# A change to a kernel

A Trainium2 kernel in Tile for eight cores. Each change is traced through the code before it is run; then its result is given, and at the end why.

## The inputs

From the reference program:

~~~python
D_MODEL = 1024
BATCH = 1
SEQ = 512
DEPTH = 2
N_MIXERS = 4
RMS_EPS = 1e-6
LN_EPS = 1e-5
SSD_EXPAND = 2
SSD_D_INNER = SSD_EXPAND * D_MODEL
SSD_HEAD_DIM = 64
SSD_N_HEADS = SSD_D_INNER // SSD_HEAD_DIM
SSD_N_GROUPS = 8
SSD_HEADS_PER_GROUP = SSD_N_HEADS // SSD_N_GROUPS
SSD_D_STATE = 128
SSD_CONV = 4
SSD_CHUNK = 128
SSD_BC_DIM = SSD_N_GROUPS * SSD_D_STATE
SSD_CONV_DIM = SSD_D_INNER + 2 * SSD_BC_DIM
SSD_IN_DIM = SSD_D_INNER + SSD_CONV_DIM + SSD_N_HEADS
CONF_WIDTH = D_MODEL
CONF_KERNEL = 31
LRU_WIDTH = 1280
LRU_BLOCK = 256
LRU_N_BLOCKS = LRU_WIDTH // LRU_BLOCK
LRU_CONV = 4
LRU_C = 8.0
SGU_CHUNK = 128
SGU_FFN = 4 * D_MODEL
SGU_HALF = SGU_FFN // 2
SGU_GROUPS = 8
SGU_GROUP_DIM = SGU_HALF // SGU_GROUPS
FFN_HIDDEN = 2816
FFN_CONV = 3
kernel_name = 'hybrid_interleaved_ssd_conformer_rglru_gmlp'
_first_inputs = setup_float32
_narrow_inputs = setup_float32
~~~

The reference program's inputs, by name, type and shape, before any split over the cores:

~~~text
x: bfloat16 [1, 512, 1024]
norm_mix: bfloat16 [2, 1024]
norm_ffn: bfloat16 [2, 1024]
norm_final: bfloat16 [1024]
a_in_proj: bfloat16 [1, 1024, 6176]
a_conv_w: bfloat16 [1, 4, 4096]
a_conv_b: bfloat16 [1, 4096]
a_dt_bias: bfloat16 [1, 32]
a_log: bfloat16 [1, 32]
a_d_skip: bfloat16 [1, 32]
a_norm: bfloat16 [1, 2048]
a_out_proj: bfloat16 [1, 2048, 1024]
b_pw1_w: bfloat16 [1, 1024, 2048]
b_pw1_b: bfloat16 [1, 2048]
b_dw_w: bfloat16 [1, 31, 1024]
b_dw_b: bfloat16 [1, 1024]
b_ln_g: bfloat16 [1, 1024]
b_ln_b: bfloat16 [1, 1024]
b_pw2_w: bfloat16 [1, 1024, 1024]
b_pw2_b: bfloat16 [1, 1024]
c_in_w: bfloat16 [0, 1024, 2560]
c_in_b: bfloat16 [0, 2560]
c_conv_w: bfloat16 [0, 4, 1280]
c_conv_b: bfloat16 [0, 1280]
c_ga_w: bfloat16 [0, 5, 256, 256]
c_ga_b: bfloat16 [0, 5, 256]
c_gx_w: bfloat16 [0, 5, 256, 256]
c_gx_b: bfloat16 [0, 5, 256]
c_lambda: bfloat16 [0, 1280]
c_out_w: bfloat16 [0, 1280, 1024]
c_out_b: bfloat16 [0, 1024]
d_in_w: bfloat16 [0, 1024, 4096]
d_in_b: bfloat16 [0, 4096]
d_ln_g: bfloat16 [0, 2048]
d_ln_b: bfloat16 [0, 2048]
d_sp_w: bfloat16 [0, 8, 128, 128]
d_sp_b: bfloat16 [0, 8, 128]
d_out_w: bfloat16 [0, 2048, 1024]
d_out_b: bfloat16 [0, 1024]
f_up_w: bfloat16 [2, 1024, 5632]
f_conv_w: bfloat16 [2, 3, 5632]
f_conv_b: bfloat16 [2, 5632]
f_down_w: bfloat16 [2, 2816, 1024]
~~~

## The kernel

This version passes the check below.

~~~python
from concourse import mybir
import concourse.bass as bass
A = mybir.AluOpType
F = mybir.ActivationFunctionType
MESH = ("core_a", "core_b", "hbm")
def input_shard_spec():
    return {
        "a_out_proj": (None, MESH, None),
        "f_down_w": (None, MESH, None),
        "a_dt_bias": (None, MESH),
        "a_log": (None, MESH),
        "a_d_skip": (None, MESH),
        "a_norm": (None, MESH),
        "b_dw_w": (None, None, MESH),
        "b_dw_b": (None, MESH),
    }
def kernel(tc, ins, outs):
    nc = tc.nc
    bf, f32 = mybir.dt.bfloat16, mybir.dt.float32
    V, S, G, T = nc.vector, nc.scalar, nc.gpsimd, nc.tensor
    ds = bass.ds
    out = outs[0]
    GRP = [list(range(8))]
    W = 256
    x = ins["x"][0]
    pid = nc.partition_id()
    with tc.sbuf_pool(name="wp", bufs=1) as wp, tc.sbuf_pool(name="tp", bufs=2) as tp, \
            tc.psum_pool(name="pm", bufs=7) as pm, tc.psum_pool(name="pk", bufs=1) as pk, tc.manual_schedule():
        def wt(name, shape, dt=bf, tag=None):
            return wp.tile(shape, dt, name=name, tag=tag or name)
        def mm_ps():
            return pm.tile([128, 512], f32, name="mm")
        def sm_ps():
            return pm.tile([128, 512], f32, name="mm")
        def tr_ps():
            return pm.tile([128, 1024], bf, name="mm")
        def bc(ap, shape):
            return ap.to_broadcast(shape)
        xall = wt("xall", [128, 4, 1024], tag="shA")
        xt = [xall[:, i, :] for i in range(4)]
        xo = wt("xo", [64, 1024])
        nm_nat = wt("nm_nat", [10, 128])
        gbc = wt("gbc", [128, 1024])
        cv_nat = wt("cv_nat", [5, 512])
        p_nat = wt("p_nat", [83, 128])
        f_nat = wt("f_nat", [16, 352])
        al = wt("al", [128, 4])
        dtb = wt("dtb", [128, 4])
        dk = wt("dk", [128, 4])
        w_x = wt("w_x", [128, 8, 256], tag="shB0")
        w_b = wt("w_b", [128, 8, 128])
        w_c = wt("w_c", [128, 8, 128])
        w_z = wt("w_z", [128, 8, 256], tag="shB1")
        w_dt = wt("w_dt", [128, 8, 4])
        w_o = wt("w_o", [128, 2, 1024])
        w_up = [[wt(f"w_up0{v}", [128, 8, 352]) for v in range(2)], None]
        w_dn = [wt("w_dn0", [128, 3, 1024]), None]
        w_p2 = wt("w_p2", [128, 8, 1024])
        ident = wt("ident", [128, 128])
        identf = wt("identf", [32, 32], f32)
        ones = wt("ones", [128, 512])
        onesf = wt("onesf", [32, 128], f32)
        oinv = wt("oinv", [128, 128])
        epsc = wt("epsc", [32, 2], f32)
        U = wt("U", [128, 128])
        mneg = wt("mneg", [128, 128])
        mhalf = wt("mhalf", [128, 4], f32)
        V.memset(ones[:], 1.0)
        G.affine_select(out=ident[:], in_=ones[:, 0:128], pattern=[[-1, 128]], compare_op=A.is_equal,
                        fill=0.0, base=0, channel_multiplier=1)
        V.memset(p_nat[:], 0.0)
        V.memset(onesf[:], 1.0)
        V.memset(mhalf[:], -0.5)
        G.affine_select(out=U[:], in_=ones[:, 0:128], pattern=[[1, 128]], compare_op=A.is_ge,
                        fill=0.0, base=0, channel_multiplier=-1)
        V.memset(oinv[:], 1.0 / 1024.0)
        V.memset(epsc[:, 0:1], 1e-6)
        V.memset(epsc[:, 1:2], 1e-5)
        Q = nc.sync
        ip = ins["a_in_proj"][0]
        cw, cb_ = ins["a_conv_w"][0], ins["a_conv_b"]
        def wload(q, dst, src, c0, n):
            return q.dma_start(out=dst, in_=src[:, ds(c0, n)].rearrange("(t p) c -> p t c", p=128))
        for i in range(4):
            Q.dma_start(out=xt[i], in_=x[128 * i:128 * i + 128, :])
            if i == 1:
                wload(Q, w_x[:], ip, pid * 256 + 2048, 256)
        S.dma_start(out=gbc[:], in_=ins["norm_mix"][0].partition_broadcast(128))
        G.dma_start(out=dtb[:], in_=ins["a_dt_bias"][0].partition_broadcast(128))
        G.dma_start(out=al[:], in_=ins["a_log"][0].partition_broadcast(128))
        G.dma_start(out=cv_nat[0:4, 256:384], in_=cw[:, ds(pid * 128 + 2048, 128)])
        G.dma_start(out=cv_nat[0:4, 384:512], in_=cw[:, ds(pid * 128 + 3072, 128)])
        G.dma_start(out=cv_nat[0:4, 0:256], in_=cw[:, ds(pid * 256, 256)])
        wload(Q, w_dt[:], ip, pid * 4 + 6144, 4)
        Q.dma_start(out=cv_nat[4:5, 0:256], in_=cb_[:, ds(pid * 256, 256)])
        Q.dma_start(out=cv_nat[4:5, 256:384], in_=cb_[:, ds(pid * 128 + 2048, 128)])
        Q.dma_start(out=cv_nat[4:5, 384:512], in_=cb_[:, ds(pid * 128 + 3072, 128)])
        wload(Q, w_b[:], ip, pid * 128 + 4096, 128)
        wload(Q, w_c[:], ip, pid * 128 + 5120, 128)
        wload(Q, w_z[:], ip, pid * 256, 256)
        Q.dma_start(out=dk[:], in_=ins["a_d_skip"][0].partition_broadcast(128))
        Q.dma_start(out=nm_nat[0:8, :], in_=ins["norm_mix"][1].rearrange("(t p) -> t p", p=128))
        Q.dma_start(out=nm_nat[8:10, :], in_=ins["a_norm"][0].rearrange("(r p) -> r p", p=128))
        Q.dma_start(out=w_o[:], in_=ins["a_out_proj"][0].rearrange("(t p) c -> p t c", p=128))
        for b in range(2):
            Q.dma_start(out=xo[32 * b:32 * b + 32, :], in_=x[ds(pid * 32 + 256 * b, 32), :])
        def fcol(l, v, k):
            return 6 * v + 3 * l + k if k < 3 else 12 + 2 * v + l
        def ffn_loads(l):
            fu, fd = ins["f_up_w"][l], ins["f_down_w"][l]
            for v in range(2):
                wload(Q, w_up[l][v][:], fu, pid * 352 + 2816 * v, 352)
            Q.dma_start(out=w_dn[l][:, 0:2, :], in_=fd[0:256, :].rearrange("(t p) c -> p t c", p=128))
            Q.dma_start(out=w_dn[l][0:96, 2, :], in_=fd[256:352, :])
        for v in range(2):
            for l in range(2):
                Q.dma_start(out=f_nat[6 * v + 3 * l:6 * v + 3 * l + 3, :], in_=ins["f_conv_w"][l][:, ds(pid * 352 + 2816 * v, 352)])
            Q.dma_start(out=f_nat[12 + 2 * v:14 + 2 * v, :], in_=ins["f_conv_b"][:, ds(pid * 352 + 2816 * v, 352)])
        Q.dma_start(out=p_nat[0:16, :], in_=ins["norm_ffn"].rearrange("l (t p) -> (l t) p", p=128))
        Q.dma_start(out=p_nat[16:24, :], in_=ins["norm_final"].rearrange("(t p) -> t p", p=128))
        Q.dma_start(out=p_nat[24:32, :], in_=ins["b_pw2_b"][0].rearrange("(t p) -> t p", p=128))
        Q.dma_start(out=p_nat[32:40, :], in_=ins["b_ln_g"][0].rearrange("(t p) -> t p", p=128))
        Q.dma_start(out=p_nat[40:48, :], in_=ins["b_ln_b"][0].rearrange("(t p) -> t p", p=128))
        Q.dma_start(out=p_nat[48:50, :], in_=ins["b_pw1_b"][0].rearrange("(v c) -> v c", v=2)[:, ds(pid * 128, 128)])
        Q.dma_start(out=p_nat[50:81, :], in_=ins["b_dw_w"][0])
        Q.dma_start(out=p_nat[82:83, :], in_=ins["b_dw_b"][:, :])
        ffn_loads(0)
        Q.dma_start(out=w_p2[:], in_=ins["b_pw2_w"][0].rearrange("(t p) c -> p t c", p=128))
        NE = 9
        ex = {}
        for b in range(2):
            for hf in range(2):
                ex["ys", b, hf] = wt(f"r_ys{b}{hf}", [128, 8, 128])
            ex["sq", b] = wt(f"r_sq{b}", [128, 8, 32])
            ex["r1", b] = wt(f"r_r1{b}", [128, 8, 32], f32)
            for hf in range(2):
                ex["u1", b, hf] = wt(f"r_u1{b}{hf}", [128, 8, 128])
            for hf in range(2):
                ex["f1", b, hf] = wt(f"r_f1{b}{hf}", [128, 8, 128])
            for hf in range(2):
                ex["u2", b, hf] = wt(f"r_u2{b}{hf}", [128, 8, 128])
            ex["cf", b] = wt(f"r_cf{b}", [128, 8, 32])
        bufs = list(ex.values())
        for b in range(2):
            for hf in range(2):
                ex["u3", b, hf] = ex["u1", b, hf]
                ex["f2", b, hf] = ex["f1", b, hf]
                ex["o", b, hf] = ex["u2", b, hf]
            ex["r2", b] = ex["r1", b]
            ex["r3", b] = ex["r1", b]
        keys = list(ex)
        with tc.collective(replica_groups=GRP, shared_outs=[t_[:] for t_ in bufs], sems=len(keys)) as cc:
            sem = {k: cc.sems[i] for i, k in enumerate(keys)}
            def ag(key, src):
                n = cc.remote_dma_broadcast_einops(ex[key][:], src, remote_sem=sem[key], repeat="R p f -> S p R f")
                cc.wait_inc(sem[key], n, acquire=[ex[key][:]])
            def a2a(key, src):
                o = ex[key][:]
                n = cc.remote_dma_broadcast_einops(o, src, remote_sem=sem[key], rearrange="R p S f -> S p R f")
                cc.wait_inc(sem[key], n, acquire=[ex[key][:]])
            def a2a_half(key, half, src):
                a2a(key + (half,), src[:, :, 4 * half:4 * half + 4, :].rearrange("p s d e -> p s (d e)"))
            keep = pk.tile([128, 512], f32, name="keep")
            def warm(n):
                for _ in range(n):
                    T.matmul(keep[:], lhsT=ident[:], rhs=ones[:], start=True, stop=True)
            def run(main, plan):
                for i, _ in enumerate(main):
                    for g_ in plan.get(i, ()):
                        next(g_)
            def sums(p, lhs):
                for i, l_ in enumerate(lhs):
                    T.matmul(p[0:32, 0:1], lhsT=l_, rhs=ones[:, 0:1], start=(i == 0), stop=(i == len(lhs) - 1))
            def rstd_diag(p, scale, eps):
                v = tp.tile([32, 1], f32, name="rv")
                S.activation(v[:], p[0:32, 0:1], F.Identity, bias=epsc[0:32, (1 if eps == 1e-5 else 0):(2 if eps == 1e-5 else 1)], scale=scale)
                r = tp.tile([32, 1], f32, name="rr")
                G.tensor_tensor(r[:], v[:], mhalf[0:32, 0:1], A.pow)
                d_ = tp.tile([32, 32], f32, name="rd")
                G.tensor_scalar(d_[:], identf[:], r[:], None, A.mult)
                return d_
            def spread(p, d_):
                T.matmul(p[:, 32:64], lhsT=onesf[:], rhs=d_[:], start=True, stop=True)
                return p[:, 32:64]
            def k8(t_):
                return t_.rearrange("p (k e) -> p k e", k=8)
            def norm_late_steps(b, gcol, ukey, rkey, after=None, add=None, between=None):
                u = tp.tile([128, 8, 32], bf, name="nu")
                sq = tp.tile([128, 8, 32], bf, name="nsq")
                for hf in range(2):
                    ks = slice(4 * hf, 4 * hf + 4)
                    add(hf, ks)
                    V.tensor_tensor(u[:, ks], h[b][:, ks], bc(gcol[:, ks].unsqueeze(2), [128, 4, 32]), A.mult)
                    ag((ukey, b, hf), u[:, ks].rearrange("p k e -> p (k e)"))
                    S.activation(sq[:, ks], h[b][:, ks], F.Square)
                yield
                p = sm_ps()
                sums(p, [sq[:, k, :] for k in range(8)])
                d_ = rstd_diag(p, 1.0 / 1024.0, 1e-6)
                if after:
                    after()
                yield
                r = spread(p, d_)
                rs = tp.tile([128, 32], f32, name="nrs")
                V.tensor_copy(rs[:], r)
                ag((rkey, b), rs[:])
                yield
            def reduce_half(key, b, hf):
                p = sm_ps()
                rc = ex[key, b, hf]
                for r in range(8):
                    T.matmul(p[:, 0:128], lhsT=ident[:], rhs=rc[:, r, :], start=(r == 0), stop=(r == 7))
                return p[:, 0:128].rearrange("p (k e) -> p k e", k=4)
            def uview(key, b):
                vs = [ex[key, b, hf][:].rearrange("p r (k e) -> p r k e", k=4) for hf in range(2)]
                return lambda k: vs[k // 4][:, :, k % 4, :]
            def resid_steps(key, b, gcol, ukey, rkey, after):
                def add(hf, ks):
                    V.tensor_tensor(h[b][:, ks], reduce_half(key, b, hf), h[b][:, ks], A.add)
                yield from norm_late_steps(b, gcol, ukey, rkey, after, add)
            rsy = {}
            def ssd_rstd_steps(b):
                q = sm_ps()
                sums(q, [ex["sq", b][:, i, :] for i in range(8)])
                d_ = rstd_diag(q, 1.0 / 2048.0, 1e-6)
                yield
                r = spread(q, d_)
                rsy[b] = tp.tile([128, 32], f32, name="rsy")
                V.tensor_copy(rsy[b][:], r)
                yield
            def ssd_resid_steps(b):
                p = [reduce_half("ys", b, hf) for hf in range(2)]
                yield
                def add(hf, ks):
                    yt2 = tp.tile([128, 4, 32], f32, name="yt2")
                    V.tensor_tensor(yt2[:], p[hf], bc(rsy[b][:].unsqueeze(1), [128, 4, 32]), A.mult)
                    V.tensor_tensor(h[b][:, ks], h[b][:, ks], yt2[:], A.add)
                yield from norm_late_steps(b, g_ffn[0], "u1", "r1", None, add)
            S.preload_act_table_set("natural_log_exp_and_others")
            u0 = [wt(f"u0{b}", [128, 8, 256]) for b in range(2)]
            ss0 = [wt(f"ss0{b}", [128, 2], f32) for b in range(2)]
            r0 = [wt(f"r0{b}", [128, 2], f32) for b in range(2)]
            r0h = [wt(f"r0h{b}", [128, 4]) for b in range(2)]
            Rb = [wt(f"Rb{b}", [128, 256], f32, tag=f"gx{b}") for b in range(2)]
            junk = wt("junk", [128, 1024], tag="snd0")
            xg = [wt(f"xg{i}", [128, 1024], tag=t_) for i, t_ in enumerate(("fdg0", "fdg1", "fr0", "fr1"))]
            def sumsq(i):
                b, a_ = i // 2, ss0[i // 2][:, i % 2:i % 2 + 1]
                S.activation(junk[:], xt[i], F.Square, accum_out=a_)
            def rstd0(b):
                v0 = tp.tile([128, 2], f32, name="v0")
                V.tensor_scalar(v0[:], ss0[b][:], 1.0 / 1024.0, 1e-6, A.mult, A.add)
                G.tensor_tensor(r0[b][:], v0[:], mhalf[:, 0:2], A.pow)
            def rsplit0(b):
                V.tensor_copy(r0h[b][:, 0:2], r0[b][:])
                V.tensor_tensor(r0h[b][:, 2:4], r0[b][:], r0h[b][:, 0:2], A.subtract)
            def rspread0(b):
                p = sm_ps()
                for i in range(2):
                    for q in range(2):
                        T.matmul(p[:, 128 * i:128 * i + 128], lhsT=bc(r0h[b][:, 2 * q + i:2 * q + i + 1], [128, 128]), rhs=ident[:],
                                 start=(q == 0), stop=(q == 1))
                S.activation(Rb[b][:], p[:, 0:256], F.Copy)
            def norm0(b):
                G.tensor_tensor(u0[b][:], u0[b][:], bc(Rb[b][:].unsqueeze(1), [128, 8, 256]), A.mult)
            def scale_g(i):
                V.tensor_tensor(xg[i][:], xt[i], gbc[:], A.mult)
            def xpose(i):
                t2_ = [tr_ps(), tr_ps()]
                for k in range(8):
                    T.transpose(t2_[k // 4][:, 128 * (k % 4):128 * (k % 4) + 128], xg[i][:, 128 * k:128 * k + 128], ident[:])
                o = u0[i // 2][:, :, 128 * (i % 2):128 * (i % 2) + 128]
                S.activation(o[:, 0:4, :], t2_[0][:, 0:512].rearrange("p (k s) -> p k s", k=4), F.Copy)
                V.tensor_copy(o[:, 4:8, :], t2_[1][:, 0:512].rearrange("p (k s) -> p k s", k=4))
            pdt = sm_ps()
            def dt_mm(c):
                b = c // 2
                for k in range(8):
                    T.matmul(pdt[:, 4 * c:4 * c + 4], lhsT=u0[b][:, k, 128 * (c % 2):128 * (c % 2) + 128],
                             rhs=w_dt[:, k, :], start=(k == 0), stop=(k == 7))
            rawt = wt("rawt", [128, 4, 3 + 512])
            wsel = [lambda k: w_x[:, k, 0:128], lambda k: w_x[:, k, 128:256], lambda k: w_b[:, k, :], lambda k: w_c[:, k, :]]
            def in_mm(b, i0):
                p = mm_ps()
                for e in range(2):
                    for k in range(8):
                        T.matmul(p[:, W * e:W * e + W], lhsT=wsel[i0 + e](k), rhs=u0[b][:, k, :], start=(k == 0), stop=(k == 7))
                return p
            def in_out(b, i0, p):
                V.tensor_tensor(rawt[:, i0:i0 + 2, 3 + W * b:3 + W * b + W], p[:].rearrange("p (e t) -> p e t", e=2),
                                bc(Rb[b][:].unsqueeze(1), [128, 2, W]), A.mult)
            def in_pair(b, i0):
                in_out(b, i0, in_mm(b, i0))
            cvp = wt("cvp", [128, 4, 5], f32)
            dg = wt("dg", [128, 16, 128])
            Dc = wt("Dc", [128, 2], f32)
            gn = wt("gn", [128, 10], f32)
            def conv_params():
                t1 = tr_ps()
                for i in range(4):
                    T.transpose(t1[:, 8 * i:8 * i + 5], cv_nat[:, 128 * i:128 * i + 128], ident[0:5, 0:5])
                V.tensor_copy(cvp[:], t1[:, 0:32].rearrange("p (i k) -> p i k", i=4)[:, :, 0:5])
            def make_dg(i0):
                for i in (i0, i0 + 1):
                    G.tensor_tensor(dg[:, 4 * i:4 * i + 4, :], bc(ident[:].unsqueeze(1), [128, 4, 128]),
                                    bc(cvp[:, i, 0:4].unsqueeze(2), [128, 4, 128]), A.mult)
            act = [[wt(f"xbc{i}{b}", [128, W]) for b in range(2)] for i in range(4)]
            zs = [wt(f"zs{b}", [128, 2, W]) for b in range(2)]
            def conv_mm(b, i0):
                p = mm_ps()
                for e in range(2):
                    i = i0 + e
                    for k in range(4):
                        T.matmul(p[:, W * e:W * e + W], lhsT=dg[:, 4 * i + k, :], rhs=rawt[:, i, W * b + k:W * b + k + W], start=(k == 0), stop=(k == 3))
                return p
            def conv_out(b, i0, p):
                for e in range(2):
                    i = i0 + e
                    S.activation(act[i][b][:], p[:, W * e:W * e + W], F.Silu, bias=cvp[:, i, 4:5])
            def conv_pair(b, i0):
                conv_out(b, i0, conv_mm(b, i0))
            sumsq(0)
            sumsq(1)
            scale_g(0)
            scale_g(1)
            G.memset(rawt[:, :, 0:3], 0.0)
            warm(8)
            xpose(0)
            warm(1)
            xpose(1)
            rstd0(0)
            scale_g(2)
            rsplit0(0)
            scale_g(3)
            sumsq(2)
            sumsq(3)
            px = in_mm(0, 0)
            rspread0(0)
            rstd0(1)
            in_out(0, 0, px)
            xpose(2)
            xpose(3)
            V.tensor_copy(identf[:], ident[0:32, 0:32])
            V.tensor_scalar(mneg[:], U[:], 30000.0, -30000.0, A.mult, A.add)
            rsplit0(1)
            conv_params()
            make_dg(0)
            for c in range(4):
                dt_mm(c)
            rspread0(1)
            p02 = in_mm(0, 2)
            norm0(0)
            make_dg(2)
            ea = wt("ea", [128, 4], f32)
            S.activation(ea[:], al[:], F.Exp)
            dv = wt("dv", [128, 4, 4], f32)
            for c in range(4):
                V.scalar_tensor_tensor(dv[:, c, :], pdt[:, 4 * c:4 * c + 4], r0[c // 2][:, c % 2:c % 2 + 1], dtb[:], A.mult, A.add)
            dn = wt("dn", [128, 4, 4], f32)
            V.scalar_tensor_tensor(dn[:], dv[:], -1.0, dv[:], A.mult, A.min)
            de = wt("de", [128, 4, 4], f32)
            S.activation(de[:], dn[:], F.Exp)
            dl = wt("dl", [128, 4, 4], f32)
            S.activation(dl[:], de[:], F.Ln, bias=1.0)
            dts = wt("dts", [128, 4, 4], f32)
            V.scalar_tensor_tensor(dts[:], dv[:], 0.0, dl[:], A.max, A.add)
            dA = wt("dA", [128, 4, 4], f32)
            V.scalar_tensor_tensor(dA[:], dts[:], -1.0, bc(ea[:].unsqueeze(1), [128, 4, 4]), A.mult, A.mult)
            dh = wt("dh", [128, 16])
            V.tensor_copy(dh[:], dA[:].rearrange("p c j -> p (c j)"))
            nacs = wt("nacs", [128, 16], f32)
            Eall = wt("Eall", [128, 4, 4, 128], tag="shD")
            Ee = [Eall[:, c] for c in range(4)]
            Ll = [wt(f"Ll{c}", [128, 4, 128]) for c in range(4)]
            def decay(c):
                R = mm_ps()
                for j in range(4):
                    q = 4 * c + j
                    T.matmul(R[:, 128 * j:128 * j + 128], lhsT=bc(dh[:, q:q + 1], [128, 128]), rhs=U[:], start=True, stop=True)
                Rv = R[:].rearrange("p (j t) -> p j t", j=4)
                Rm = tp.tile([128, 4, 128], f32, name="Rm")
                for j in range(4):
                    V.scalar_tensor_tensor(Rm[:, j, :], Rv[:, j, :], nacs[:, 4 * c + j:4 * c + j + 1], mneg[:], A.add, A.add)
                if c > 0:
                    S.activation(Ee[c], Rv, F.Exp)
                S.activation(Ll[c][:], Rm[:], F.Exp)
            pac = sm_ps()
            T.matmul(pac[:, 0:16], lhsT=U[:], rhs=dh[:], start=True, stop=True)
            V.tensor_scalar(nacs[:], pac[:, 0:16], -1.0, None, A.mult)
            decay(0)
            decay(1)
            in_out(0, 2, p02)
            decay(2)
            decay(3)
            in_pair(1, 0)
            conv_pair(0, 0)
            conv_pair(0, 2)
            in_pair(1, 2)
            norm0(1)
            def z_mm(b, i):
                p = mm_ps()
                for k in range(8):
                    T.matmul(p[:, 0:W], lhsT=w_z[:, k, 128 * i:128 * i + 128], rhs=u0[b][:, k, :], start=(k == 0), stop=(k == 7))
                return p
            def z_out(b, i, p):
                S.activation(zs[b][:, i, :], p[:, 0:W], F.Silu)
            def z_half(b, i):
                z_out(b, i, z_mm(b, i))
            pc = wt("pc", [128, 83], f32)
            t2 = tr_ps()
            T.transpose(t2[:, 0:83], p_nat[:], ident[0:83, 0:83])
            V.tensor_copy(pc[:], t2[:, 0:83])
            fc = wt("fc", [128, 3, 16], f32)
            t3 = tr_ps()
            for m in range(3):
                mp = 128 if m < 2 else 96
                T.transpose(t3[0:mp, 16 * m:16 * m + 16], f_nat[:, 128 * m:128 * m + mp], ident[0:16, 0:16])
            V.tensor_copy(fc[:, 0:2, :], t3[:, 0:32].rearrange("p (m k) -> p m k", m=2))
            V.tensor_copy(fc[0:96, 2, :], t3[0:96, 32:48])
            g_ffn = [pc[:, 0:8], pc[:, 8:16]]
            g_fin, p2b, lng, lnb = pc[:, 16:24], pc[:, 24:32], pc[:, 32:40], pc[:, 40:48]
            fdg = [wt(f"fdgd{l}", [128, 4, 3, 128], tag=f"fdg{l}") for l in range(2)]
            def make_fdg(l, only=None):
                for i, (m, v) in enumerate(((0, 0), (1, 0), (2, 0), (2, 1))):
                    if only is not None and i != only:
                        continue
                    mp = 128 if m < 2 else 96
                    G.tensor_tensor(fdg[l][0:mp, i], bc(ident[0:mp, :].unsqueeze(1), [mp, 3, 128]),
                                    bc(fc[0:mp, m, fcol(l, v, 0):fcol(l, v, 0) + 3].unsqueeze(2), [mp, 3, 128]), A.mult)
            id4 = wt("id4", [128, 32])
            V.tensor_tensor(id4[:], ident[:, 0:32], ident[:, 32:64], A.add)
            V.tensor_tensor(id4[:], id4[:], ident[:, 64:96], A.add)
            V.tensor_tensor(id4[:], id4[:], ident[:, 96:128], A.add)
            dwd = wt("dwd", [128, 4, 8, 32])
            dwp = wt("dwp", [128, 4, 8])
            make_fdg(0)
            for g in range(4):
                for sh in range(4):
                    G.tensor_copy(dwp[32 * sh:32 * sh + 32, g, :], pc[32 * g:32 * g + 32, 50 + sh:50 + sh + 29:4])
            G.tensor_tensor(dwd[:].rearrange("p g q c -> p (g q) c"), bc(id4[:].unsqueeze(1), [128, 32, 32]),
                            bc(dwp[:].rearrange("p g q -> p (g q)").unsqueeze(2), [128, 32, 32]), A.mult)
            hb = wt("hb", [128, 1], f32)
            V.tensor_scalar(hb[:], pc[:, 49:50], 0.5, None, A.mult)
            V.tensor_copy(Dc[0:64, :], dk[0:64, 0:4:2])
            V.tensor_copy(Dc[64:128, :], dk[64:128, 1:4:2])
            t0 = tr_ps()
            T.transpose(t0[:, 0:10], nm_nat[:], ident[0:10, 0:10])
            V.tensor_copy(gn[:], t0[:, 0:10])
            for t in range(2):
                V.tensor_scalar(w_o[:, t, :], w_o[:, t, :], gn[:, 8 + t:9 + t], None, A.mult)
            St = wt("St", [128, 4, 64], f32)
            state = {}
            def core_a(c):
                b, cs = c // 2, slice(128 * (c % 2), 128 * (c % 2) + 128)
                BT, CT = act[2][b][:, cs], act[3][b][:, cs]
                pcb = sm_ps()
                T.matmul(pcb[:, 0:128], lhsT=BT, rhs=CT, start=True, stop=True)
                ptx = tr_ps()
                if c < 3:
                    T.transpose(ptx[:, 256:384], BT, ident[:])
                T.transpose(ptx[:, 0:128], act[0][b][:, cs], ident[:])
                T.transpose(ptx[:, 128:256], act[1][b][:, cs], ident[:])
                cbm = tp.tile([128, 128], bf, name="cbm")
                S.activation(cbm[:], pcb[:, 0:128], F.Copy)
                M = tp.tile([128, 4, 128], bf, name="M")
                V.tensor_tensor(M[:], Ll[c][:], bc(cbm[:].unsqueeze(1), [128, 4, 128]), A.mult)
                xd = tp.tile([128, 4, 64], bf, name="xd")
                V.tensor_tensor(xd[:], ptx[:, 0:256].rearrange("p (j e) -> p j e", j=4),
                                bc(dts[:, c, :].unsqueeze(2), [128, 4, 64]), A.mult)
                CE = Bn = xw = None
                if c < 3:
                    Bn = tp.tile([128, 128], bf, name="Bn")
                    S.activation(Bn[:], ptx[:, 256:384], F.Copy)
                    xw = tp.tile([128, 4, 64], bf, name="xw")
                    V.tensor_tensor(xw[:], xd[:], bc(Ll[c][:, :, 127:128], [128, 4, 64]), A.mult)
                if c > 0:
                    CE = tp.tile([128, 4, 128], bf, name="CE")
                    V.tensor_tensor(CE[:], Ee[c], bc(CT.unsqueeze(1), [128, 4, 128]), A.mult)
                state[c] = (M, xd, CE, Bn, xw)
            def core_s(c):
                M, xd, CE, Bn, xw = state[c]
                pst = sm_ps()
                T.matmul(pst[:, 0:256], lhsT=Bn[:], rhs=xw[:].rearrange("p j e -> p (j e)"), start=True, stop=True)
                psv = pst[:, 0:256].rearrange("p (j e) -> p j e", j=4)
                Sb = tp.tile([128, 4, 64], bf, name="Sb")
                if c == 0:
                    V.tensor_copy(Sb[:], psv)
                    V.tensor_copy(St[:], psv)
                else:
                    sd_ = tp.tile([128, 4, 64], f32, name="sd")
                    V.tensor_tensor(sd_[:], St[:], bc(Ee[c][:, :, 127:128], [128, 4, 64]), A.mult)
                    V.tensor_tensor(Sb[:], sd_[:], psv, A.add)
                    if c < 2:
                        V.tensor_tensor(St[:], sd_[:], psv, A.add)
                state["S", c + 1] = Sb
            def core_y(c, pyv):
                cs = slice(128 * (c % 2), 128 * (c % 2) + 128)
                M, xd, CE, Bn, xw = state[c]
                for j in range(4):
                    o = pyv[64 * (j % 2):64 * (j % 2) + 64, j // 2, cs]
                    T.matmul(o, lhsT=xd[:, j, :], rhs=M[:, j, :], start=True, stop=(c == 0))
                    if c > 0:
                        T.matmul(o, lhsT=state["S", c][:, j, :], rhs=CE[:, j, :], start=False, stop=True)
            def y_out(b, pyv):
                snd = wt(f"s_ys{b}", [128, 8, 8, 32], tag=f"snd{b}")
                yg, sq, yds = [], [], []
                for i in range(2):
                    yds.append(tp.tile([128, W], bf, name="yd"))
                    V.scalar_tensor_tensor(yds[i][:], act[i][b][:], Dc[:, i:i + 1], pyv[:, i, :], A.mult, A.add)
                for i in range(2):
                    yd = yds[i]
                    g_ = tp.tile([128, W], bf, name=f"yg{i}")
                    V.tensor_tensor(g_[:], yd[:], zs[b][:, i, :], A.mult)
                    q_ = tp.tile([128, W], bf, name="ysq")
                    S.activation(q_[:], g_[:], F.Square)
                    yg.append(g_)
                    sq.append(q_)
                yield
                sqs = tp.tile([128, W], bf, name="sqs")
                V.tensor_tensor(sqs[:], sq[0][:], sq[1][:], A.add)
                a2a(("sq", b), sqs[:].rearrange("p (s e) -> p s e", s=8))
                yield
                for d2 in range(4):
                    p = mm_ps()
                    for e in range(2):
                        d = 2 * d2 + e
                        for t in range(2):
                            T.matmul(p[:, W * e:W * e + W], lhsT=w_o[:, t, 128 * d:128 * d + 128], rhs=yg[t][:], start=(t == 0), stop=(t == 1))
                    o = snd[:, :, 2 * d2:2 * d2 + 2, :].rearrange("p s d e -> p d s e")
                    i_ = p[:].rearrange("p (d s e) -> p d s e", d=2, s=8)
                    if b == 0 or d2 % 2 == 0:
                        S.activation(o, i_, F.Copy)
                    else:
                        V.tensor_copy(o, i_)
                    if d2 % 2 == 1:
                        a2a_half(("ys", b), d2 // 2, snd)
                    yield
            core_a(0)
            core_a(1)
            conv_pair(1, 2)
            py0 = mm_ps()
            pyv0 = py0[:].rearrange("p (a t) -> p a t", a=2)
            core_s(0)
            conv_pair(1, 0)
            core_y(0, pyv0)
            z_half(0, 0)
            core_y(1, pyv0)
            core_s(1)
            z_half(0, 1)
            yo = y_out(0, pyv0)
            next(yo)
            next(yo)
            z_half(1, 0)
            core_a(2)
            core_a(3)
            next(yo)
            next(yo)
            next(yo)
            yr = ssd_rstd_steps(0)
            next(yr)
            for _ in yo:
                pass
            h = [wt(f"h{b}", [128, 8, 32], f32) for b in range(2)]
            t4 = tr_ps()
            for k in range(8):
                T.transpose(t4[:, 64 * k:64 * k + 64], xo[:, 128 * k:128 * k + 128], ident[0:64, 0:64])
            for b in range(2):
                V.tensor_copy(h[b][:], t4[:, 0:512].rearrange("p (k s) -> p k s", k=8)[:, :, 32 * b:32 * b + 32])
            z_half(1, 1)
            py1 = mm_ps()
            pyv1 = py1[:].rearrange("p (a t) -> p a t", a=2)
            core_s(2)
            core_y(2, pyv1)
            core_y(3, pyv1)
            rs0 = ssd_resid_steps(0)
            rs0 = ssd_resid_steps(0)
            next(yr)
            next(rs0)
            yo = y_out(1, pyv1)
            next(yo)
            next(rs0)
            next(yo)
            warm(3)
            next(yo)
            next(yo)
            next(rs0)
            next(yo)
            next(yo)
            for _ in yo:
                pass
            warm(2)
            w_p1 = wt("w_p1", [128, 2, 8, 128], tag="shD")
            w_p1a, w_p1g = w_p1[:, 0], w_p1[:, 1]
            w_up[1] = [wt(f"w_up1{v}", [128, 8, 352], tag=f"shB{v}") for v in range(2)]
            w_dn[1] = wt("w_dn1", [128, 3, 1024], tag="shA")
            def fdg_steps():
                for i in range(4):
                    make_fdg(1, i)
                    yield
            def load_steps():
                p1, fd = ins["b_pw1_w"][0], ins["f_down_w"][1]
                V.memset(w_p1[0:1, :, 0, 0:1], 0.0)
                wload(Q, w_p1a, p1, pid * 128, 128)
                wload(Q, w_p1g, p1, pid * 128 + 1024, 128)
                yield
                for v in range(2):
                    V.memset(w_up[1][v][0:1, 0, 0:1], 0.0)
                    wload(Q, w_up[1][v][:], ins["f_up_w"][1], pid * 352 + 2816 * v, 352)
                    yield
                V.memset(w_dn[1][0:1, :, 0:1], 0.0)
                Q.dma_start(out=w_dn[1][:, 0:2, :], in_=fd[0:256, :].rearrange("(t p) c -> p t c", p=128))
                Q.dma_start(out=w_dn[1][0:96, 2, :], in_=fd[256:352, :])
                yield
            frs = {}
            def ffn_steps(l, ukey, rkey, fkey, b):
                if b == 0:
                    frs[l] = [wt(f"fr{l}{m}", [128, 2, 2 + 512], tag=f"fr{m}") for m in range(3)]
                    for m in range(3):
                        G.memset(frs[l][m][:, :, 0:2], 0.0)
                fr = frs[l]
                uv = uview(ukey, b)
                rr_ = ex[rkey, b][:]
                res = [None] * 3
                val = [None] * 3
                def col(m, v, k):
                    mp = 128 if m < 2 else 96
                    return fc[0:mp, m, fcol(l, v, k):fcol(l, v, k) + 1]
                def scaled(m, vs, p):
                    mp = 128 if m < 2 else 96
                    n = len(vs)
                    V.tensor_tensor(fr[m][0:mp, vs[0]:vs[0] + n, 2 + W * b:2 + W * b + W].rearrange("p v (r e) -> p v r e", r=8),
                                    p[0:mp, 0:n * W].rearrange("p (v r e) -> p v r e", v=n, r=8),
                                    bc(rr_[0:mp].unsqueeze(1), [mp, n, 8, 32]), A.mult)
                def value(m):
                    mp = 128 if m < 2 else 96
                    rr = fr[m][0:mp, 1, :]
                    a0 = tp.tile([128, W], bf, name="fa0")
                    V.tensor_scalar(a0[0:mp, :], rr[:, 2 + W * b:2 + W * b + W], col(m, 1, 2), col(m, 1, 3), A.mult, A.add)
                    a1 = tp.tile([128, W], bf, name="fa1")
                    V.scalar_tensor_tensor(a1[0:mp, :], rr[:, 1 + W * b:1 + W * b + W], col(m, 1, 1), a0[0:mp, :], A.mult, A.add)
                    a2 = tp.tile([128, W], bf, name="fa2")
                    V.scalar_tensor_tensor(a2[0:mp, :], rr[:, W * b:W * b + W], col(m, 1, 0), a1[0:mp, :], A.mult, A.add)
                    val[m] = a2
                def up(m):
                    mp = 128 if m < 2 else 96
                    p = mm_ps()
                    for i, v in enumerate((0, 1) if m < 2 else (1, 0)):
                        if i == 1 and m > 0:
                            gate(m - 1)
                        if m == 2 and i == 1:
                            p = mm_ps()
                        o = W * v if m < 2 else 0
                        po = p[0:mp, o:o + W].rearrange("p (r e) -> p r e", r=8)
                        for k in range(8):
                            T.matmul(po, lhsT=w_up[l][v][:, k, 128 * m:128 * m + mp], rhs=uv(k), start=(k == 0), stop=(k == 7))
                        if m == 2:
                            scaled(m, [v], p)
                        elif i == 1:
                            scaled(m, [0, 1], p)
                        yield
                    if m < 2:
                        value(m)
                def tap(m, v):
                    mp = 128 if m < 2 else 96
                    pq = mm_ps()
                    for k in range(3):
                        T.matmul(pq[0:mp, 0:W], lhsT=fdg[l][0:mp, m + v, k, 0:mp], rhs=fr[m][0:mp, v, W * b + k:W * b + k + W], start=(k == 0), stop=(k == 2))
                    return pq
                def gate(m):
                    mp = 128 if m < 2 else 96
                    vq = tap(m, 1) if m == 2 else None
                    pq = tap(m, 0)
                    sg = tp.tile([128, W], bf, name="fsg")
                    S.activation(sg[0:mp, :], pq[0:mp, 0:W], F.Silu, bias=col(m, 0, 3))
                    av = tp.tile([128, W], bf, name=f"fav{m}")
                    if m == 2:
                        V.scalar_tensor_tensor(av[0:mp, :], vq[0:mp, 0:W], col(m, 1, 3), sg[0:mp, :], A.add, A.mult)
                    else:
                        V.tensor_tensor(av[0:mp, :], sg[0:mp, :], val[m][0:mp, :], A.mult)
                    res[m] = av
                yield from up(0)
                yield from up(1)
                yield from up(2)
                snd = wt(f"s_{fkey}{b}", [128, 8, 8, 32], tag=f"snd{b}")
                pd = [mm_ps() for _ in range(4)]
                def down(d2, ms):
                    for e in range(2):
                        d = 2 * d2 + e
                        for m in ms:
                            mp = 128 if m < 2 else 96
                            T.matmul(pd[d2][:, W * e:W * e + W], lhsT=w_dn[l][0:mp, m, 128 * d:128 * d + 128], rhs=res[m][0:mp, :],
                                     start=(m == 0 and e == 0), stop=(m == 2 and e == 1))
                for d2 in range(4):
                    down(d2, (0,))
                gate(2)
                yield
                for d2 in range(4):
                    down(d2, (1,))
                yield
                for d2 in range(4):
                    down(d2, (2,))
                    o = snd[:, :, 2 * d2:2 * d2 + 2, :].rearrange("p s d e -> p d s e")
                    i_ = pd[d2][:].rearrange("p (d s e) -> p d s e", d=2, s=8)
                    if d2 % 2 == 1:
                        S.activation(o, i_, F.Copy)
                    else:
                        V.tensor_copy(o, i_)
                    if d2 % 2 == 1:
                        a2a_half((fkey, b), d2 // 2, snd)
                yield
            gx = [wt(f"gx{g}", [128, 30 + 512], tag=f"gx{g}") for g in range(4)]
            for g in range(4):
                G.memset(gx[g][:], 0.0)
            def add_bias2(b):
                def f():
                    G.tensor_tensor(h[b][:], h[b][:], bc(p2b.unsqueeze(2), [128, 8, 32]), A.add)
                return f
            def conf_steps(b):
                uv = uview("u2", b)
                for v, w_ in ((0, w_p1g), (1, w_p1a)):
                    p = mm_ps()
                    po = p[:, 0:W].rearrange("p (r e) -> p r e", r=8)
                    for k in range(8):
                        T.matmul(po, lhsT=w_[:, k, :], rhs=uv(k), start=(k == 0), stop=(k == 7))
                    pn = tp.tile([128, W], bf, name="ysq")
                    V.tensor_tensor(pn[:].rearrange("p (r e) -> p r e", r=8), po, ex["r2", b][:], A.mult)
                    if v == 0:
                        th = tp.tile([128, W], bf, name="th")
                        S.activation(th[:], pn[:], F.Tanh, bias=hb[:], scale=0.5)
                        sg = tp.tile([128, W], bf, name="csg")
                        V.tensor_scalar(sg[:], th[:], 0.5, 0.5, A.mult, A.add)
                    else:
                        gl = tp.tile([128, W], bf, name="yd")
                        V.scalar_tensor_tensor(gl[:], pn[:], pc[:, 48:49], sg[:], A.add, A.mult)
                        n_ = 0
                        for g in range(4):
                            for sh in range(4):
                                o = gx[g][32 * sh:32 * sh + 32, 30 + W * b - sh:30 + W * b - sh + W]
                                if sh == 3:
                                    G.tensor_copy(o, gl[32 * g:32 * g + 32, :])
                                elif n_ % 5 == 2:
                                    S.activation(o, gl[32 * g:32 * g + 32, :], F.Copy)
                                else:
                                    V.tensor_copy(o, gl[32 * g:32 * g + 32, :])
                                n_ += 1
                    yield
                q = mm_ps()
                for k in range(8):
                    for g in range(4):
                        T.matmul(q[32 * g:32 * g + 32, 0:W], lhsT=dwd[:, g, k, :], rhs=gx[g][:, W * b + 4 * k:W * b + 4 * k + W], start=(k == 0), stop=(k == 7))
                cs_ = wt(f"s_cf{b}", [128, 8, 32])
                S.activation(cs_[:].rearrange("p s e -> p (s e)"), q[:, 0:W], F.Identity, bias=pc[:, 82:83])
                a2a(("cf", b), cs_[:])
                yield
            def ln_steps(b):
                rc = ex["cf", b]
                pmn = sm_ps()
                for k in range(8):
                    T.matmul(pmn[:, 0:32], lhsT=oinv[:], rhs=rc[:, k, :], start=(k == 0), stop=(k == 7))
                xc = tp.tile([128, 8, 32], f32, name="xc")
                V.scalar_tensor_tensor(xc[:], bc(pmn[:, 0:32].unsqueeze(1), [128, 8, 32]), -1.0, rc[:], A.mult, A.add)
                sq = tp.tile([128, 8, 32], bf, name="nsq")
                S.activation(sq[:], xc[:], F.Square)
                xg = tp.tile([128, 8, 32], f32, name="hg")
                G.tensor_tensor(xg[:], xc[:], bc(lng.unsqueeze(2), [128, 8, 32]), A.mult)
                yield
                q = sm_ps()
                sums(q, [sq[:, k, :] for k in range(8)])
                d_ = rstd_diag(q, 1.0 / 1024.0, 1e-5)
                yield
                r = spread(q, d_)
                xr = tp.tile([128, 8, 32], f32, name="yt2")
                V.tensor_tensor(xr[:], xg[:], bc(r.unsqueeze(1), [128, 8, 32]), A.mult)
                xb = tp.tile([128, 8, 32], f32, name="yt2")
                V.tensor_tensor(xb[:], xr[:], bc(lnb.unsqueeze(2), [128, 8, 32]), A.add)
                si = tp.tile([128, 8, 32], bf, name="si")
                S.activation(si[:], xb[:], F.Silu)
                yield
                def add(hf, ks):
                    p = mm_ps()
                    for d in range(4):
                        for k in range(8):
                            T.matmul(p[:, 32 * d:32 * d + 32], lhsT=w_p2[:, k, 512 * hf + 128 * d:512 * hf + 128 * d + 128], rhs=si[:, k, :],
                                     start=(k == 0), stop=(k == 7))
                    V.tensor_tensor(h[b][:, ks], p[:, 0:128].rearrange("p (k e) -> p k e", k=4), h[b][:, ks], A.add)
                yield from norm_late_steps(b, g_ffn[1], "u3", "r3", None, add)
            def final_steps(b):
                sq = tp.tile([128, 8, 32], bf, name="nsq")
                u = tp.tile([128, 8, 32], bf, name="nu")
                for hf in range(2):
                    ks = slice(4 * hf, 4 * hf + 4)
                    V.tensor_tensor(h[b][:, ks], reduce_half("f2", b, hf), h[b][:, ks], A.add)
                    S.activation(sq[:, ks], h[b][:, ks], F.Square)
                for hf in range(2):
                    ks = slice(4 * hf, 4 * hf + 4)
                    V.tensor_tensor(u[:, ks], h[b][:, ks], bc(g_fin[:, ks].unsqueeze(2), [128, 4, 32]), A.mult)
                yield
                q = sm_ps()
                sums(q, [sq[:, k, :] for k in range(8)])
                v = tp.tile([128, 1], f32, name="fv")
                for i in range(4):
                    V.tensor_scalar(v[32 * i:32 * i + 32, :], q[0:32, 0:1], 1.0 / 1024.0, 1e-6, A.mult, A.add)
                r = tp.tile([128, 1], f32, name="frs")
                G.tensor_tensor(r[:], v[:], mhalf[:, 0:1], A.pow)
                pt_ = tr_ps()
                for k in range(8):
                    T.transpose(pt_[32 * (k // 2):32 * (k // 2) + 32, 128 * (k % 2):128 * (k % 2) + 128], u[:, k, :], ident[:])
                yield
                so = wt(f"s_o{b}", [128, 256])
                for hf in range(2):
                    cs = slice(128 * hf, 128 * hf + 128)
                    V.tensor_scalar(so[:, cs], pt_[:, cs], r[:], None, A.mult)
                    ag(("o", b, hf), so[:, cs])
                yield
            yr, rs1, ld, fs = ssd_rstd_steps(1), ssd_resid_steps(1), load_steps(), fdg_steps()
            run(ffn_steps(0, "u1", "r1", "f1", 0),
                {0: [rs0, ld, yr, rs1], 1: [yr, rs1], 3: [rs1, ld], 4: [rs1], 5: [ld, fs], 6: [fs], 7: [fs], 8: [fs]})
            c0, c1 = conf_steps(0), conf_steps(1)
            q0 = resid_steps("f1", 0, gn[:, 0:8], "u2", "r2", add_bias2(0))
            q1 = resid_steps("f1", 1, gn[:, 0:8], "u2", "r2", add_bias2(1))
            l0, l1 = ln_steps(0), ln_steps(1)
            run(ffn_steps(0, "u1", "r1", "f1", 1), {2: [q0], 3: [q0, ld], 4: [q0], 5: [c0, c0], 7: [c0]})
            warm(6)
            next(l0)
            next(q1)
            next(l0)
            warm(3)
            next(q1)
            warm(2)
            next(l0)
            warm(2)
            next(q1)
            next(c1)
            next(l0)
            next(c1)
            next(l0)
            f0, f1 = final_steps(0), final_steps(1)
            run(ffn_steps(1, "u3", "r3", "f2", 0), {0: [l0, c1], 2: [l1], 3: [l1], 4: [l1], 5: [l1], 6: [l1], 7: [l1]})
            run(ffn_steps(1, "u3", "r3", "f2", 1), {2: [f0], 3: [f0], 5: [f0]})
            warm(9)
            for _ in f1:
                pass
        for b in range(2):
            for hf in range(2):
                for q in range(4):
                    (nc.sync if b == 0 or hf == 0 else S).dma_start(
                        out=out[0][256 * b:256 * b + 256, 256 * q + 128 * hf:256 * q + 128 * hf + 128].rearrange("(r s) e -> s r e", r=8),
                        in_=ex["o", b, hf][32 * q:32 * q + 32, :, :])
~~~

## The check

Each version is built for the chip and then run in the instruction-level simulator with its race detector on. The run must end, and the outputs must be finite and agree with the reference within bounds. A version can fail by a data race, a semaphore race, a deadlock, NaN or inf, wrong values, a read of memory that it has not written, or a refusal by the build. The simulator fills memory that was never written with NaN and refuses most reads of bytes that still belong to an earlier tile. Tile gives a tile its slot at its first write; tiles of one tag take their slots in the order in which the code first writes them, while other ready work may be reordered; a deadlock over slots is found when the kernel is built.

## Change 1, to the kernel above

~~~diff
--- before.py
+++ after.py
@@ -141,11 +141,16 @@
                 ex["u2", b, hf] = wt(f"r_u2{b}{hf}", [128, 8, 128])
             ex["cf", b] = wt(f"r_cf{b}", [128, 8, 32])
         bufs = list(ex.values())
+        outb = []
         for b in range(2):
             for hf in range(2):
                 ex["u3", b, hf] = ex["u1", b, hf]
                 ex["f2", b, hf] = ex["f1", b, hf]
-                ex["o", b, hf] = ex["u2", b, hf]
+            ob = wt(f"r_o{b}", [128, 8, 256])
+            bufs.append(ob)
+            outb.append(ob)
+            for hf in range(2):
+                ex["o", b, hf] = ob[64 * hf:64 * hf + 64]
             ex["r2", b] = ex["r1", b]
             ex["r3", b] = ex["r1", b]
         keys = list(ex)
@@ -237,7 +242,7 @@
                     V.tensor_tensor(h[b][:, ks], h[b][:, ks], yt2[:], A.add)
                 yield from norm_late_steps(b, g_ffn[0], "u1", "r1", None, add)
             S.preload_act_table_set("natural_log_exp_and_others")
-            u0 = [wt(f"u0{b}", [128, 8, 256]) for b in range(2)]
+            u0 = outb
             ss0 = [wt(f"ss0{b}", [128, 2], f32) for b in range(2)]
             r0 = [wt(f"r0{b}", [128, 2], f32) for b in range(2)]
             r0h = [wt(f"r0h{b}", [128, 4]) for b in range(2)]
@@ -395,17 +400,6 @@
             in_pair(1, 0)
             conv_pair(0, 0)
             conv_pair(0, 2)
-            in_pair(1, 2)
-            norm0(1)
-            def z_mm(b, i):
-                p = mm_ps()
-                for k in range(8):
-                    T.matmul(p[:, 0:W], lhsT=w_z[:, k, 128 * i:128 * i + 128], rhs=u0[b][:, k, :], start=(k == 0), stop=(k == 7))
-                return p
-            def z_out(b, i, p):
-                S.activation(zs[b][:, i, :], p[:, 0:W], F.Silu)
-            def z_half(b, i):
-                z_out(b, i, z_mm(b, i))
             pc = wt("pc", [128, 83], f32)
             t2 = tr_ps()
             T.transpose(t2[:, 0:83], p_nat[:], ident[0:83, 0:83])
@@ -448,6 +442,17 @@
             V.tensor_copy(gn[:], t0[:, 0:10])
             for t in range(2):
                 V.tensor_scalar(w_o[:, t, :], w_o[:, t, :], gn[:, 8 + t:9 + t], None, A.mult)
+            in_pair(1, 2)
+            norm0(1)
+            def z_mm(b, i):
+                p = mm_ps()
+                for k in range(8):
+                    T.matmul(p[:, 0:W], lhsT=w_z[:, k, 128 * i:128 * i + 128], rhs=u0[b][:, k, :], start=(k == 0), stop=(k == 7))
+                return p
+            def z_out(b, i, p):
+                S.activation(zs[b][:, i, :], p[:, 0:W], F.Silu)
+            def z_half(b, i):
+                z_out(b, i, z_mm(b, i))
             St = wt("St", [128, 4, 64], f32)
             state = {}
             def core_a(c):
@@ -732,6 +737,7 @@
                     else:
                         gl = tp.tile([128, W], bf, name="yd")
                         V.scalar_tensor_tensor(gl[:], pn[:], pc[:, 48:49], sg[:], A.add, A.mult)
+                        yield
                         n_ = 0
                         for g in range(4):
                             for sh in range(4):
@@ -808,9 +814,9 @@
                 yield
                 so = wt(f"s_o{b}", [128, 256])
                 for hf in range(2):
-                    cs = slice(128 * hf, 128 * hf + 128)
-                    V.tensor_scalar(so[:, cs], pt_[:, cs], r[:], None, A.mult)
-                    ag(("o", b, hf), so[:, cs])
+                    cs = slice(64 * hf, 64 * hf + 64)
+                    V.tensor_scalar(so[cs, :], pt_[cs, 0:256], r[cs, :], None, A.mult)
+                    ag(("o", b, hf), so[cs, :])
                 yield
             yr, rs1, ld, fs = ssd_rstd_steps(1), ssd_resid_steps(1), load_steps(), fdg_steps()
             run(ffn_steps(0, "u1", "r1", "f1", 0),
@@ -819,7 +825,7 @@
             q0 = resid_steps("f1", 0, gn[:, 0:8], "u2", "r2", add_bias2(0))
             q1 = resid_steps("f1", 1, gn[:, 0:8], "u2", "r2", add_bias2(1))
             l0, l1 = ln_steps(0), ln_steps(1)
-            run(ffn_steps(0, "u1", "r1", "f1", 1), {2: [q0], 3: [q0, ld], 4: [q0], 5: [c0, c0], 7: [c0]})
+            run(ffn_steps(0, "u1", "r1", "f1", 1), {2: [q0], 3: [q0, ld], 4: [q0], 5: [c0, c0, c0], 7: [c0]})
             warm(6)
             next(l0)
             next(q1)
@@ -828,21 +834,20 @@
             next(q1)
             warm(2)
             next(l0)
-            warm(2)
+            next(c1)
             next(q1)
+            next(l0)
             next(c1)
             next(l0)
             next(c1)
-            next(l0)
             f0, f1 = final_steps(0), final_steps(1)
-            run(ffn_steps(1, "u3", "r3", "f2", 0), {0: [l0, c1], 2: [l1], 3: [l1], 4: [l1], 5: [l1], 6: [l1], 7: [l1]})
-            run(ffn_steps(1, "u3", "r3", "f2", 1), {2: [f0], 3: [f0], 5: [f0]})
+            run(ffn_steps(1, "u3", "r3", "f2", 0), {0: [l0, c1], 1: [l1], 3: [l1], 4: [l1], 6: [l1], 7: [l1], 8: [l1]})
+            run(ffn_steps(1, "u3", "r3", "f2", 1), {2: [f0], 3: [f0], 4: [f0]})
             warm(9)
             for _ in f1:
                 pass
         for b in range(2):
-            for hf in range(2):
-                for q in range(4):
-                    (nc.sync if b == 0 or hf == 0 else S).dma_start(
-                        out=out[0][256 * b:256 * b + 256, 256 * q + 128 * hf:256 * q + 128 * hf + 128].rearrange("(r s) e -> s r e", r=8),
-                        in_=ex["o", b, hf][32 * q:32 * q + 32, :, :])
+            for q in range(4):
+                (nc.sync if b == 0 or q % 2 == 0 else S).dma_start(
+                    out=out[0][256 * b:256 * b + 256, 256 * q:256 * q + 256].rearrange("(r s) e -> s r e", r=8),
+                    in_=outb[b][32 * q:32 * q + 32, :, :])
~~~

### Trace

**Step 1. Inventory, in diff order.**
- Hunk 1: new tiles `r_o0`, `r_o1`, `[128, 8, 256]` bf16, appended to `bufs` (shared outs). `ex["o", b, hf]` becomes a 64-partition slice of one instead of an alias of `u2`.
- Hunk 2: `u0 = outb`, so tiles `u0{b}` vanish and the shared tiles hold the normed input.
- Hunks 3 and 4: `in_pair(1, 2)`, `norm0(1)` and the z helpers move below the `w_o` scaling.
- Hunk 5: an extra `yield` in `conf_steps` after `gl`.
- Hunk 6: `final_steps` halves by partition (`64 * hf`), not by column.
- Hunk 7: first `ffn_steps(0, ..., 1)` plan gets `c0` three times at index 5.
- Hunk 8: `next(c1)`/`next(l0)` reordered, one `warm(2)` removed, the plans for `l1` and `f0` shifted, and the output DMAs rewritten.

**Step 2. Space and keys.** Two 4 KiB `u0` tiles leave and two 4 KiB `r_o` tiles arrive, so the growth is zero. `keys` holds the same entries, so `sems=len(keys)` is unchanged.

**Step 3. Can a peer's `o` write land on `u0` bytes still being read?** Reads of `u0[b]` are in `dt_mm`, `in_mm`, `norm0` and `z_mm`. The last, `z_half(1, 1)`, fills `zs[1]`, which `y_out(1, ...)` multiplies into `yg` before `a2a_half(("ys", b), ...)` sends. A peer's `o` send needs `f2`, which needs `u3`, and back through `u2` and `u1` to every core's `ys`. For b=0, `o` likewise follows `f2` of b=0, which sits after `l0`, after `cf`; its own `u0[0]` reads feed `ys` of b=0. That chain orders each peer write after each local read.

**Step 4. Are the `o` shapes consistent?** The source `so[cs, :]` is `[64, 256]`; the destination slice is `[64, 8, 256]`; the pattern `R p f -> S p R f` has R=8, p=64, f=256. For hf=1, `cs` is 64:128 and source and destination both sit on partitions 64 to 127. `r[cs, :]` and `pt_[cs, 0:256]` start on partition 64 too. VectorE reading bf16 PSUM is allowed at element alignment, and only one tensor input is in PSUM.

**Step 5. Output mapping.** `pt_` puts block k on partitions 32*(k//2), columns 128*(k%2). For q=3, partitions 96..127, columns 0..255 carry features 768..1023. The DMA writes `out` columns 256*3 to 1023 with row = 32*r + s. This agrees, and both halves are acquired in `ag` before the DMAs.

**Step 6. Moved blocks.** `in_pair(1, 2)` fills `rawt[:, 2:4, 259:515]`; its reader `conv_pair(1, 2)` comes after `core_a(1)`, still later. `norm0(1)` scales `u0[1]` after `in_mm(1, 2)` read it raw and before `z_half(1, 0)`. `Rb[1]` uses tag `gx1`, whose next tenant is memset much later. The PSUM tiles `t2`, `t3`, `t0` are each copied out by V before the moved matmul group's drain. No trouble there.

**Step 7. Counts of generator steps.** `conf_steps` now yields after v=0, after `gl`, after the copies, and after `a2a`: four. `c0` gets 3 at index 5 and 1 at index 7. `c1` gets three `next` calls and one in the plan at 0. `l0` has six yields (three, plus three from `norm_late_steps`): five `next` calls and one at plan 0. `l1` gets 1, 3, 4, 6, 7, 8: six, and `ffn_steps` yields nine times (0 to 8), so index 8 exists. `f0` gets three. No StopIteration arises.

**Step 8. Does the new order of `c1` respect its inputs?** The sequence after the change reads: `next(l0)`, `next(q1)`, `next(l0)`, `warm(3)`, `next(q1)`, `warm(2)`, `next(l0)`, `next(c1)`, `next(q1)`, `next(l0)`, `next(c1)`, ... So `c1` first runs after two steps of `q1`.

`q1` is `resid_steps("f1", 1, ..., "u2", "r2", ...)`. Its first step sends `("u2", 1, hf)`. Its second makes `d_` and calls `add_bias2(1)`. Only its third does `r = spread(p, d_)`, `V.tensor_copy(rs[:], r)`, `ag((rkey, b), rs[:])`, which sends r2 and issues `cc.wait_inc(sem["r2", 1], ...)`.

The first step of `c1` runs to the end of the v=0 trip. It executes `uv = uview("u2", 1)` matmuls, which are covered by the first step of `q1`, then `V.tensor_tensor(pn[:]..., po, ex["r2", b][:], A.mult)` with b=1. At that place nothing has waited on `sem["r2", 1]`.

**Step 9. Which bytes does that read see?** `ex["r2", b] = ex["r1", b]`, so the buffer `r_r11` was last acquired for `("r1", 1)` and holds the first FFN's scale. It is initialised, so neither NaN nor a never-written read follows. In the old text the third `next(q1)` preceded the first `next(c1)`, so the wait came first.

**Step 10. Is the early read ordered with the peers' r2 writes?** On the core itself, V runs the read, then `tensor_copy(rs)`, then the send, so this core's own contribution comes after its read. A peer's contribution comes from the peer's own third `q1` step. That needs the peer's f1 reduction and, through PE order, its u2 matmuls, which need this core's u2 sends. Those sends come from the first `q1` step, before this core's V read, and do not wait for it. So no chain leads from this core's read to a peer's write of `r_r11`. The Trainium skill says engines synchronize only through semaphores; none joins these two accesses. The read and seven remote writes are unordered, on every schedule.

**Step 11. The `c0` side.** `q0` is stepped at 2, 3, 4 and `c0` starts at 5, so r2 of b=0 is waited for. At plan 0, `c1`'s last step sends `cf` before `l1` starts at 1. `f0` follows `ffn_steps(1, ..., 0)`.

**Step 12. Weighing.** The certain fault is the early `next(c1)`. It would also give stale r1 scales, hence wrong values, if nothing stopped the run, but the unordered remote write against the local read should be reported by the race detector before outputs are compared. The buffer merge itself looks sound. The forecast is a data race on `r_r11`.

Verdict before the run: it fails with a data race (chance of passing: 4 in 100).

### Result

The version failed with a data race.

~~~text
concourse.bass_interp.WorkerRaceCondition: Worker process crashed during simulation: 1 (exit code 1), 2 (exit code 1), 3 (exit code 1), 4 (exit code 1), 5 (exit code 1), 6 (exit code 1), 7 (exit code 1)
Worker 1 raised bass_rust.RaceCondition: Multi-core race on r_r11_210: prior op issued by core 0, current op issued by core 2 (detected on core 0)
WRITE(r_r11_210) without proper synchronization with prior op READ(r_r11_210) which is core 0 DVE instruction #177, but this WRITE is only synchronized with core 0 DVE instructions through #174.
Prior Instruction I-1568 : DVE TensorTensor wait:S[PE_88]>=695 out=[dt.bfloat16@ysq_1567_set:[[256, 128], [1, 256]]] in=[dt.float32@mm_1558_set:[[512, 128], [1, 256]], dt.float32@r_r11_210_set:[[256, 128], [1, 256]]] op=AluOpType.mult  update:S[DVE_88]++1 layer=timed_kernel
Current Instruction I-1576 :  PL RemoteDMABroadcastHostgenTriggerAnt wait:S[DVE_88]>=179 out=[dt.float32@r_r11_210_set:[[256, 128], [1, 256]]] in=[dt.float32@nrs_1574_set:[[32, 128], [1, 32]]] contiguous_bytes=128 remote_sem=137 remote_sem_name=collective_36_88 local_sem_update=SyncUpdate(sync_type='semaphore', id=162, ant_name='DMAHOSTGEN3_88', update_mode='sem-add-imm', update_value=16, update_reg=None) src_stride_d=0 src_stride_i=262144 src_stride_j=0 dst_stride_s=128 dst_stride_i=262144 dst_stride_j=0 dim_i=128 dim_j=1 dst_shared=False cce=0 cce_dtype=0 replica_group_size=8 port_peer_only= [cut]
Prior Instruction Traceback:
File "kernel.py", line 837, in kernel
next(c1)
File "kernel.py", line 731, in conf_steps
V.tensor_tensor(pn[:].rearrange("p (r e) -> p r e", r=8), po, ex["r2", b][:], A.mult)
Current Instruction Traceback:
File "kernel.py", line 838, in kernel
next(q1)
~~~

## Trying a fix

Steps 8 to 10 found this fault. The READ, DVE #177 on core 0, is the first next(c1) at line 837; core 2's WRITE to r_r11_210 comes from next(q1) at line 838, ordered only through #174. Exchanging these lines makes the r2 wait cover the read.

~~~diff
--- before.py
+++ after.py
@@ -835,6 +835,6 @@
             warm(2)
             next(l0)
+            next(q1)
             next(c1)
-            next(q1)
             next(l0)
             next(c1)
~~~

The third step of q1 now issues the r2 send and its acquire before c1 reads r_r11, so that read waits for all eight writers. Step counts stay the same: three calls of c1 plus one in the plan, five of l0 plus one. No tile is added, and q1's PSUM tile is no longer held across a c1 step. What remains is a fault the early stop hid, in the u0 and o merge or the half-partition broadcasts; their chains and shapes look sound. Chance of passing: 86 in 100.

The patched version passed the check.

The run confirms that the patched version passes the whole check; it was not run on a chip. The patch cures the fault: the multiply now comes after the r2 wait. It gives up one part of the change, the v=0 matmuls of `c1`, which need u2 but not r2, ahead of the third step of `q1`. The `u0` and `r_o` merge, the half-partition sends and the shifted plans passed only together; no run tested one alone.

## Why change 1 failed

The deciding rule is the tool's: a `cc.wait_inc` runs nothing itself by default and, of this core's accesses of the acquired buffer, holds only those that come later in the code. Before the change, the third `next(q1)` stood ahead of the first `next(c1)`, so the multiply was such a later access.

A chip would be harmed (not run): I-1576 waits for `S[DVE_88]>=179` on its issuing core and sends `nrs_1574`, traced after this read. VectorE is strict FIFO by the Trainium skill, so core 0's own r2 slice cannot have arrived, and `pn` uses an r1 scale there.

The trace in hindsight. The forecast was right. Steps 8 to 10 decided it, and they hold. The message names core 2, one of the seven peers that the trace counted. The first result left the `u0` and `r_o` merge open, because the race stopped the run; the patched version keeps that merge and passed, which agrees with steps 3 to 5.

To carry over. When generator steps are reordered, check that each step reading a remotely written buffer still comes after the step that issues its `wait_inc`, above all where two exchange keys share one buffer.
